# A change to a kernel

A Trainium2 kernel in Tile. Each change is traced through the code before it is run; then its result is given, and at the end why.

## The inputs

From the reference program:

~~~python
D_MODEL = 1024
BATCH = 1
SEQ = 256
DEPTH = 2
MIX_WIDTH = D_MODEL
GDN_HEADS = 4
GDN_HEAD_DIM = 128
GDN_WIDTH = GDN_HEADS * GDN_HEAD_DIM
GDN_CONV = 4
GDN_CHUNK = 64
NSA_HEADS = 8
NSA_KV_HEADS = 2
NSA_HEAD_DIM = 64
NSA_WIDTH = NSA_HEADS * NSA_HEAD_DIM
NSA_KV_WIDTH = NSA_KV_HEADS * NSA_HEAD_DIM
CMP_LEN = 32
CMP_STRIDE = 16
CMP_HIDDEN = 2 * NSA_HEAD_DIM
SEL_BLOCK = 64
N_SELECT = 16
WINDOW = 512
Q_BLOCK = 128
ROPE_THETA = 500000.0
ROT_DIM = NSA_HEAD_DIM // 4
D_FF = 2816
N_ADA = 9
NORM_EPS = 1e-6
IN_SIZES = (3 * GDN_WIDTH, GDN_WIDTH, GDN_HEADS, GDN_HEADS,
            NSA_WIDTH, NSA_KV_WIDTH, NSA_KV_WIDTH, NSA_KV_WIDTH,
            NSA_KV_WIDTH, NSA_KV_WIDTH, NSA_KV_WIDTH, 3 * NSA_HEADS)
IN_WIDTH = sum(IN_SIZES)
kernel_name = "hybrid_gdn_nsa_macaron_adaln"
~~~

The reference program's inputs, by name, type and shape:

~~~text
x: float32 [1, 256, 1024]
c: float32 [1, 1024]
positions: int32 [1, 256]
ada_w: float32 [2, 1024, 9216]
ada_b: float32 [2, 9216]
norm_g: float32 [2, 3, 1024]
ffn_w_in: float32 [2, 2, 1024, 5632]
ffn_w_out: float32 [2, 2, 2816, 1024]
mix_w_in: float32 [2, 1024, 3360]
gdn_conv_w: float32 [2, 4, 1536]
gdn_a_log: float32 [2, 4]
gdn_dt_bias: float32 [2, 4]
gdn_norm_g: float32 [2, 128]
cmp_pe_k: float32 [2, 32, 64]
cmp_w1_k: float32 [2, 2048, 128]
cmp_w2_k: float32 [2, 128, 64]
cmp_pe_v: float32 [2, 32, 64]
cmp_w1_v: float32 [2, 2048, 128]
cmp_w2_v: float32 [2, 128, 64]
nsa_norm_g: float32 [2, 64]
mix_w_out: float32 [2, 1024, 1024]
final_norm_g: float32 [1024]
~~~

## The kernel

This version passes the check below. Parts that the changes do not touch are left out, as marked.

~~~python
from contextlib import ExitStack
import concourse.bass as bass
import concourse.tile as tile
from concourse import mybir
from concourse._compat import with_exitstack
F32 = mybir.dt.float32
F32R = mybir.dt.float32r
BF16 = mybir.dt.bfloat16
I32 = mybir.dt.int32
U8 = mybir.dt.uint8
AF = mybir.ActivationFunctionType
OP = mybir.AluOpType
# ... lines 13 to 15 left out
T = 256
DEPTH = 2
KT = 8
DFF = 2816
NF = 22
# ... lines 21 to 48 left out
def kernel_body(ctx: ExitStack, tc: tile.TileContext, A: dict, out: bass.AP, dbg=None):
    nc = tc.nc
    V, S, G, PE = nc.vector, nc.scalar, nc.gpsimd, nc.tensor
    dbg = dbg or {}
    cst = ctx.enter_context(tc.tile_pool(name="cst", bufs=1))
    wp = ctx.enter_context(tc.tile_pool(name="wp", bufs=1))
    work = ctx.enter_context(tc.tile_pool(name="work", bufs=1))
    hpool = work
    ps = ctx.enter_context(tc.tile_pool(name="ps", bufs=1, space=PSUM))
    def fr(ap):
        return ap.bitcast(F32)
# ... lines 60 to 62 left out
    def acc():
        return ps.tile([128, 512], F32, tag="acc", name="acc", bufs=4)
    def sm():
        return ps.tile([128, 512], F32, tag="sm", name="sm", bufs=4)
# ... lines 67 to 74 left out
    nc.sync.dma_start(early[80:128], dram("norm_g", 0, [[128, 48], [1, 128]]))
    ident = CC[:, C_ID:C_ID + 128]
    U1 = CC[:, C_U:C_U + 128]
    W1 = CC[:, C_W:C_W + 128]
# ... lines 79 to 84 stand in the diff
        items.append(("a", (l, p), None, None))
    def full(raw, shape, pat):
        n = 1
        for s in shape:
            n *= s
        v = raw[:, :n]
        return v.rearrange(f"p ({pat}) -> p {pat}", **dict(zip(pat.split(), shape)))
    def ffn_in_items(l, i):
        for u in range(11):
            def dma(raw, u=u):
                r = full(raw, (8, 2, 256), "k s c")
# ... lines 96 to 98 left out
                            nc.sync.dma_start(r[:, :, s, j * 128:(j + 1) * 128],
                                              dram("ffn_w_in", s * DFF + j * 128, [[2 * DFF, 128], [128 * 2 * DFF, 8], [1, 128]]))
                    return
# ... lines 102 to 109 stand in the diff
            for kh in range(2):
                def dma(raw, u=u, kh=kh):
# ... lines 112 to 119 stand in the diff
            def dma(raw):
# ... lines 121 to 133 stand in the diff
        unit("z", 1536, 512, False)
        def dma(raw):
            r = full(raw, (2, 16, 128), "y k c")
            for y, nm in enumerate("kv"):
                nc.sync.dma_start(r[:, y], dram(f"cmp_w1_{nm}", l * 2048 * 128, [[128, 128], [128 * 128, 16], [1, 128]]))
        items.append(("c", ("cw", l), dma, None))
    def mix_out_items(l):
        for u in range(2):
            def dma(raw, u=u):
                r = full(raw, (8, 512), "k c")
                nc.sync.dma_start(r[:, 0:4], dram("mix_w_out", l * D * D + u * 512, [[D, 128], [128 * D, 4], [1, 512]]))
                for g in range(2):
# ... lines 146 to 153 stand in the diff
        order = []
        for l in range(DEPTH):
            for f in (lambda: ffn_in_items(l, 0), lambda: ffn_out_items(l, 0), lambda: mix_in_items(l),
# ... lines 157 to 165 left out
        for n, l, i, j in plan:
            for h in range(2):
                at.setdefault(n + h, []).append((l, 6 * i + 2 * j + h))
        for n, w in enumerate(ws):
            for p in at.pop(n, []):
                a_item(*p)
# ... lines 172 to 178 stand in the diff
            kind, name, dma, _ = items[st["dma"]]
            raw = wp.tile([128, 4096], F32, tag="raw", name="raw", bufs=RAWB)
            if kind != "a":
                dma(raw)
            else:
                l, p = name
                for h in range(2):
                    nc.sync.dma_start(full(raw, (8, 512), "k c")[:, 4 * h:4 * h + 4],
                                      dram("ada_w", l * D * 9 * D + h * 4 * 128 * 9 * D + p * 512,
                                           [[9 * D, 128], [128 * 9 * D, 4], [1, 512]]))
            st["raw"][st["dma"]] = raw
            st["dma"] += 1
    def produce():
        i, j = st["next"]
        issue_dma()
        kind, name, _, subs = items[i]
        if kind == "c":
            st["whole"] = (name, i, st["raw"][i])
            st["next"] = (i + 1, 0)
            return
        raw = st["raw"][i]
        if kind == "a":
            ada_piece(name, raw)
            j = 0
# ... lines 203 to 210 stand in the diff
            V.tensor_tensor(lw, src, fr(h), op=OP.subtract)
            st["made"].append(((name, j), h, lw))
            n = len(subs)
        if j + 1 < n:
            st["next"] = (i, j + 1)
        else:
            st["next"] = (i + 1, 0)
            del st["raw"][i]
            if "whole" not in st:
                st["done"] = i + 1
            issue_dma()
    def whole(name):
        while "whole" not in st:
            produce()
        assert st["whole"][0] == name
        return st["whole"][2]
    def whole_done():
        i = st.pop("whole")[1]
        st["done"] = st["next"][0]
        issue_dma()
    def more():
        i = st["next"][0]
        return i < len(items) and not ("whole" in st and i >= st["whole"][1] + RAWB)
    def take(name, j):
        while not st["made"]:
            produce()
        key, h, lw = st["made"].pop(0)
        assert key == (name, j), (key, name, j)
        while len(st["made"]) < SPB - 1 and more():
            produce()
        run_deferred()
        return h, lw
    def run_deferred():
        d, st["deferred"] = st["deferred"], []
        for n, f in d:
            if n <= 0:
                f()
            else:
                st["deferred"].append((n - 1, f))
    mod = [cst.tile([128, 72], F32, name=f"mod{l}") for l in range(DEPTH)]
# ... lines 251 to 254 left out
    convw = cst.tile([128, 128], F32, name="convw")
# ... lines 256 to 260 left out
    def late_vectors():
        r = work.tile([128, 2, 128], F32, tag="nsq", name="late", bufs=2)
        G.dma_start(r[0:8, 0], dram("final_norm_g", 0, [[128, 8], [1, 128]]))
        G.dma_start(r[8:10, 0], dram("gdn_norm_g", 0, [[128, 2], [1, 128]]))
        for g in range(2):
            G.dma_start(r[10:12, 0, g * 64:(g + 1) * 64], dram("nsa_norm_g", 0, [[64, 2], [1, 64]]))
        G.dma_start(r[12:44, 0], dram("cmp_pe_k", 0, [[128, 32], [1, 128]]))
        G.dma_start(r[44:116, 0], dram("ada_b", 9 * D, [[128, 72], [1, 128]]))
        G.dma_start(r[0:96, 1], dram("gdn_conv_w", 0, [[128, 96], [1, 128]]))
        G.dma_start(r[96:128, 1], dram("cmp_pe_v", 0, [[128, 32], [1, 128]]))
        q = sm()
        PE.transpose(q[:, 0:116], r[0:116, 0], ident[0:116, 0:116])
        PE.transpose(q[:, 128:256], r[:, 1], ident)
        V.tensor_copy(lcols, q[:, 0:116])
        V.tensor_copy(convw, q[:, 128:256])
# ... lines 276 to 279 left out
    def ada_piece(lp, raw):
        l, p = lp
        r = full(raw, (8, 512), "k c")
        if l == 0 and p < 2:
            q = acc()
            for k in range(8):
                PE.matmul(q[0:1, :], cond[:, k:k + 1], r[:, k], start=(k == 0), stop=(k == 7))
            row = wp.tile([1, 512], F32, tag="adt", name="row")
            S.activation(row, q[0:1, :], AF.Copy)
            q = acc()
            for j in range(4):
                PE.matmul(q[:, j:j + 1], row[0:1, j * 128:(j + 1) * 128], ones[0:1, 0:1], start=True, stop=True)
            V.tensor_add(mod[l][:, 4 * p:4 * p + 4], q[:, 0:4], adab[l][:, 4 * p:4 * p + 4])
            return
        a = wp.tile([128, 512], F32, tag="ada", name="ada", bufs=2)
        V.tensor_scalar(a, r[:, 0], cond[:, 0:1], None, op0=OP.mult)
        for k in range(1, 8):
            V.scalar_tensor_tensor(a, r[:, k], cond[:, k:k + 1], a, op0=OP.mult, op1=OP.add)
        tr = wp.tile([128, 512], F32, tag="adt", name="adt")
        V.transpose(tr, a)
        if p % 2 == 0:
            st["ar"] = wp.tile([128, 2, 16], F32, tag="adr", name="adr", bufs=2)
        V.tensor_reduce(st["ar"][:, p % 2], tr.rearrange("p (c i) -> p c i", i=32), axis=AX.X, op=OP.add)
        if p % 2 == 1:
            ar = st["ar"]
            def fin():
                q = sm()
# ... lines 307 to 313 stand in the diff
    half = cst.tile([128, 8], F32, name="half")
    V.memset(half, -0.5)
    halfp = cst.tile([128, 8], F32, name="halfp")
# ... lines 317 to 322 left out
    def load_x():
        xr = work.tile([128, 2, D], F32, tag="hl", name="xr")
        for b in range(2):
            nc.sync.dma_start(xr[:, b], dram("x", b * 128 * D, [[D, 128], [1, D]]))
        for kk in range(4):
            q = acc()
            for k in range(2):
                for b in range(2):
                    PE.transpose(q[:, k * 256 + b * 128:k * 256 + (b + 1) * 128],
                                 xr[:, b, (2 * kk + k) * 128:(2 * kk + k + 1) * 128], ident)
            S.activation(xT[:, 2 * kk:2 * kk + 2], q.rearrange("p (k t) -> p k t", k=2), AF.Copy)
    nst = {}
# ... lines 335 to 351 stand in the diff
        else:
            sq = work.tile([128, T], F32, tag="nsq", name="nsq", bufs=2)
            S.activation(sq, xT[:, m], AF.Square)
            if last:
                nst["sq"] = sq
            else:
                G.tensor_add(nst["S"], nst["S"], sq)
    def norm_cols():
        q = sm()
        for b in range(2):
            o = q[:, b * 128:(b + 1) * 128]
            PE.matmul(o, nst["S"][:, b * 128:(b + 1) * 128], ones, start=True, stop=False)
            PE.matmul(o, nst["sq"][:, b * 128:(b + 1) * 128], ones, start=False, stop=True)
        v = work.tile([128, 2], F32, tag="nv", name="nv", bufs=2)
        V.tensor_scalar(v, q[:, 0:256:128], 1.0 / D, EPS, op0=OP.mult, op1=OP.add)
        r = work.tile([128, 2], F32, tag="nr", name="nr", bufs=2)
        G.tensor_tensor(r, v, half[:, 0:2], op=OP.pow)
        return r
    def norm_rows():
        r = norm_cols()
        q = sm()
        for b in range(2):
            PE.matmul(q[:, b * 128:(b + 1) * 128], r[:, b:b + 1].to_broadcast([128, 128]), ident, start=True, stop=True)
        return q
    def norm_modulate(l, i):
        with tc.high_priority(offset=PRI):
# ... lines 378 to 451 stand in the diff
                    V.scalar_tensor_tensor(xT[:, m], qs[j][:, 0:256], gate[:, m:m + 1], xT[:, m], op0=OP.mult, op1=OP.add)
                    norm_add(m, m == KT - 1)
    CS = cst.tile([128, 2, 16], F32, name="CS")
    SN = cst.tile([128, 2, 16], F32, name="SN")
    gl = cst.tile([128, DEPTH, 2, 4], F32, name="gl")
    def mix_consts():
        for s in range(7):
            for a in range(2):
                V.tensor_scalar(LM[:, a, s], CC[:, C_LV:C_LV + 128], float((s + 1) * (1 - 2 * a)), None, op0=OP.is_equal)
        for l in range(DEPTH):
            G.dma_start(gl[:, l, 0], dram("gdn_a_log", l * 4, [[0, 128], [1, 4]]))
            G.dma_start(gl[:, l, 1], dram("gdn_dt_bias", l * 4, [[0, 128], [1, 4]]))
        pi = cst.tile([128, 2], I32, name="pi")
        G.dma_start(pi, dram("positions", 0, [[1, 128], [128, 2]]))
        V.tensor_copy(identb, ident)
        V.tensor_scalar(mask_kq, W1, NEG, None, op0=OP.mult)
        up = work.tile([128, 128], F32, tag="nsq", name="up", bufs=2)
        V.tensor_sub(up, U1, ident)
        V.tensor_scalar(mask_qk, up, NEG, None, op0=OP.mult)
        V.tensor_copy(cmask, CC[:, C_CM:C_CM + 128].rearrange("p (b c) -> p b c", b=2))
        pf = cst.tile([128, 2], F32, name="pf")
        V.tensor_copy(pf, pi)
        ang = cst.tile([128, 2, 16], F32, name="ang")
        inv = CC[:, C_INV:C_INV + 8]
        for b in range(2):
            V.tensor_scalar(ang[:, b, 0:8], inv, pf[:, b:b + 1], None, op0=OP.mult)
            V.tensor_copy(ang[:, b, 8:16], ang[:, b, 0:8])
        n = cst.tile([128, 2, 16], F32, name="angn")
        big = 12582912.0
        V.tensor_scalar(n, ang, 0.15915494309189535, None, op0=OP.mult)
        V.tensor_scalar(n[:, :, 8:16], n[:, :, 8:16], 0.25, None, op0=OP.add)
        V.tensor_scalar(n, n, big, None, op0=OP.add)
        V.tensor_scalar(n, n, big, None, op0=OP.subtract)
        import numpy as np
        c1 = 6.28125
        c2 = float(np.float32(int((2 * np.pi - c1) * 2 ** 18) / 2 ** 18))
        c3 = float(np.float32(2 * np.pi - c1 - c2))
        for c in (c1, c2, c3):
            V.scalar_tensor_tensor(ang, n, -c, ang, op0=OP.mult, op1=OP.add)
        V.tensor_scalar(ang[:, :, 8:16], ang[:, :, 8:16], float(np.float32(np.pi / 2)), None, op0=OP.add)
        lim = 3.1415925
        V.tensor_scalar(ang, ang, lim, -lim, op0=OP.min, op1=OP.max)
        sc = cst.tile([128, 2, 16], F32, name="sc")
        S.activation(sc, ang, AF.Sin)
        for b in range(2):
            for h in range(2):
                V.tensor_copy(CS[:, b, 8 * h:8 * h + 8], sc[:, b, 8:16])
# ... lines 499 to 504 stand in the diff
        mix_out(l, *y)
    def mix_body(l, hh, hl, work):
        outer = hpool
        M = {}
# ... lines 509 to 516 left out
        G.memset(vp, 0.0)
        qkv = work.tile([128, 12, T], F32, tag="qkv", name="qkv")
        sz = work.tile([128, 4, T], F32, tag="sz", name="sz")
        def ytiles():
# ... lines 521 to 550 stand in the diff
                S.activation(qn[:, b, 0:4, 0], qs[b][:, 8:264].rearrange("p (r d) -> p r d", r=4), AF.Copy)
# ... lines 552 to 571 stand in the diff
            for b in range(2):
                S.activation(qn[:, b, 3, 1], qs[b][:, 0:64], AF.Copy)
                S.activation(kn[:, b, 0:3].rearrange("p a g d -> p (a g d)"), qs[b][:, 64:448], AF.Copy)
            yield
            qs = nat("n2", 408)
            for b in range(2):
                for g in range(2):
                    V.tensor_copy(vp[:, b, 0, g, g * 64:(g + 1) * 64], qs[b][:, g * 64:(g + 1) * 64])
                    V.tensor_copy(vp[:, b, 1, g, g * 64:(g + 1) * 64], qs[b][:, 256 + g * 64:256 + (g + 1) * 64])
                S.activation(kn[:, b, 3].rearrange("p g d -> p (g d)"), qs[b][:, 128:256], AF.Copy)
                V.tensor_copy(gr[:, b].rearrange("p h c -> p (h c)"), qs[b][:, 384:408])
            M["nat"] = True
            yield
            for j in range(2):
                q = proj_t("z", j)
                S.activation(sz[:, 2 * j:2 * j + 2], q.rearrange("p (h t) -> p h t", h=2), AF.Silu)
                V.tensor_scalar(sz[:, 2 * j:2 * j + 2], sz[:, 2 * j:2 * j + 2], lcols[:, 8 + l:9 + l], None, op0=OP.mult)
                yield
            M["z"] = True
# ... lines 591 to 594 left out
        def beta_g():
            e = small("e1")
            S.activation(e, ba[:, :, 0:4], AF.Exp, scale=-1.0)
            V.tensor_scalar(e, e, 1.0, None, op0=OP.add)
# ... lines 599 to 601 left out
            xa = small("xa")
            V.tensor_tensor(xa, ba[:, :, 4:8], gl[:, l, 1][:, None, :].to_broadcast([128, 2, 4]), op=OP.add)
            ab = small("ab")
            V.scalar_tensor_tensor(ab, xa, -1.0, xa, op0=OP.mult, op1=OP.max)
# ... lines 606 to 615 left out
            for k in range(7, 0, -1):
                V.scalar_tensor_tensor(p, p, 1.0 / (2 * k + 1), s2, op0=OP.add, op1=OP.mult)
            V.scalar_tensor_tensor(p, p, 1.0, s, op0=OP.add, op1=OP.mult)
            V.tensor_scalar(p, p, 2.0, None, op0=OP.mult)
            V.scalar_tensor_tensor(p, xa, 0.0, p, op0=OP.max, op1=OP.add)
            V.scalar_tensor_tensor(gg, p, -1.0, nea[:, None, :].to_broadcast([128, 2, 4]), op0=OP.mult, op1=OP.mult)
        def bc(ap, n):
            return ap[:, :, None].to_broadcast([ap.shape[0], ap.shape[1], n])
        def gdn():
            while not M.get("qkv"):
                yield "wait"
            qT, kT, vT = qkv[:, 0:4], qkv[:, 4:8], qkv[:, 8:12]
            def sums(src, o):
                sq = work.tile([128, 4, T], F32, tag="gm", name="sq")
                S.activation(sq, src, AF.Square)
                for b in range(2):
                    q = sm()
                    for h in range(4):
                        PE.matmul(q[:, h * 128:(h + 1) * 128], sq[:, h, b * 128:(b + 1) * 128], ones, start=True, stop=True)
                    V.tensor_scalar(o[:, b], q[:, 0:512:128], EPS, None, op0=OP.add)
            ss = small("ss")
            sums(kT, ss)
            yield
# ... lines 639 to 642 left out
            G.tensor_tensor(rt.rearrange("p b h -> p (b h)"), ss.rearrange("p b h -> p (b h)"), halfp, op=OP.pow)
            qst = small("qst")
            sums(qT, qst)
            V.tensor_scalar(qst, qst, 128 * EPS, None, op0=OP.mult)
            yield
# ... lines 648 to 654 stand in the diff
                if c == 1:
                    PE.matmul(q, W1, bc(gg[:, 0], 128), start=True, stop=False)
                    PE.matmul(q, ones, gm[:, 1], start=False, stop=True)
                else:
                    PE.matmul(q, W1, gm[:, c // 2], start=True, stop=False)
                    PE.matmul(q, identb, mk, start=False, stop=True)
# ... lines 661 to 667 stand in the diff
                for q, src in ((q1, kT), (q2, qT)):
                    PE.matmul(q[:, 0:256], kT[:, h, 0:128], src[:, h], start=True, stop=True)
                    PE.matmul(q[:, 256:384], kT[:, h, 128:256], src[:, h, 128:256], start=True, stop=True)
                for b in range(2):
                    V.scalar_tensor_tensor(NT[:, b, h], q1[:, 256 * b:256 * b + 128], wneg[:, b, h:h + 1], dec[:, h, 2 * b],
                                           op0=OP.mult, op1=OP.mult)
# ... lines 674 to 680 stand in the diff
                    PE.transpose(q[:, h * 128:(h + 1) * 128], vT[:, h, b * 128:(b + 1) * 128], ident)
                V.tensor_tensor(vs[:, b], q.rearrange("p (h t) -> p h t", h=4), bc(rt[:, b], 128), op=OP.mult)
                yield
            TVP = work.tile([128, 3, 2, 4, 128], F32, tag="qkv", name="TVP")
            Tt, Vt, Pt = TVP[:, 0], TVP[:, 1], TVP[:, 2]
            def lm(a, s):
                return LM[:, a, s][:, None, :].to_broadcast([128, 4, 128])
            for b in range(2):
                G.tensor_copy(Vt[:, b], ident[:, None, :].to_broadcast([128, 4, 128]))
                V.copy_predicated(Vt[:, b], lm(1, 0), NT[:, b])
            for b in range(2):
                q = sm()
                for h in range(4):
                    PE.transpose(q[:, h * 128:(h + 1) * 128], Vt[:, b, h], ident)
                S.activation(Tt[:, b], q.rearrange("p (h t) -> p h t", h=4), AF.Copy)
            yield
            for s in range(1, 7):
                pt = [None, None]
                for b in range(2):
                    q = sm()
# ... lines 701 to 703 left out
                    S.activation(pt[b], q.rearrange("p (h t) -> p h t", h=4), AF.Copy)
                    yield
                for b in range(2):
                    qv = sm()
                    for h in range(4):
                        PE.matmul(qv[:, h * 128:(h + 1) * 128], pt[b][:, h], Vt[:, b, h], start=True, stop=True)
                    if s < 6:
                        qt = sm()
# ... lines 712 to 733 left out
            while not M.get("z"):
                yield "wait"
# ... lines 736 to 756 left out
            for hp in range(2):
                q = sm()
                for c in range(2):
                    for b in range(2):
                        o = c * 256 + b * 128
                        PE.matmul(q[:, o:o + 128], rs[:, b, 2 * hp + c:2 * hp + c + 1].to_broadcast([128, 128]), ident,
                                  start=True, stop=True)
                y = sz[:, 2 * hp:2 * hp + 2]
                yh, yl = ytiles()
                V.tensor_tensor(y, y, q.rearrange("p (h t) -> p h t", h=2), op=OP.mult)
                S.activation(yh[:, 2 * hp:2 * hp + 2], y, AF.Copy)
                V.tensor_tensor(yl[:, 2 * hp:2 * hp + 2], y, fr(yh[:, 2 * hp:2 * hp + 2]), op=OP.subtract)
                show(f"ygdn{l}{hp}", y)
                yield
        def nsa():
            while not M.get("nat"):
                yield "wait"
            ge = work.tile([128, 2, 8, 3], F32, tag="ge", name="ge")
            S.activation(ge, gr, AF.Exp, scale=-1.0)
            V.tensor_scalar(ge, ge, 1.0, None, op0=OP.add)
# ... lines 777 to 779 left out
            def rope(x, nh, b):
                c = CS[:, b][:, None, :].to_broadcast([128, nh, 16])
                s1 = SN[:, b, 0:8][:, None, :].to_broadcast([128, nh, 8])
                s2 = SN[:, b, 8:16][:, None, :].to_broadcast([128, nh, 8])
# ... lines 784 to 787 left out
                V.tensor_tensor(x[:, :, 0:16], a, d, op=OP.add)
            for b in range(2):
                rope(qn[:, b].rearrange("p r g d -> p (r g) d"), 8, b)
# ... lines 791 to 797 stand in the diff
                    for b in range(2):
                        o = c * 256 + b * 128
                        PE.transpose(q[:, o:o + 128], qn[:, b, 2 * rp + c].rearrange("p g d -> p (g d)"), ident)
                V.tensor_copy(qT[:, 2 * rp:2 * rp + 2], q.rearrange("p (r t) -> p r t", r=2))
            KB = work.tile([128, 2, 2, T], F32, tag="KB", name="KB")
            G.memset(KB, 0.0)
            q = acc()
# ... lines 805 to 808 left out
            for g in range(2):
                S.activation(KB[g * 64:(g + 1) * 64, :, g], q[g * 64:(g + 1) * 64].rearrange("p (y t) -> p y t", y=2), AF.Copy)
            yield
            hid = {}
            w1 = full(whole(("cw", l)), (2, 16, 128), "y k c")
            for kind, pe in ((0, r_pe_k(l)), (1, r_pe_v(l))):
                q = acc()
# ... lines 816 to 818 left out
                for g in range(2):
                    for par in range(2):
                        S.activation(a[par * 64:(par + 1) * 64, g], q[g * 64:(g + 1) * 64, par:256:2], AF.Copy)
                blk = work.tile([128, 16, 2, 32], F32, tag="blk", name="blk")
                G.memset(blk, 0.0)
                for g in range(2):
                    src = a[:, g]
                    src = bass.AP(tensor=src.tensor, offset=src.offset, ap=[list(src.ap[0]), [1, 16], [8, 15]])
                    V.tensor_tensor(blk[:, :, g, 0:15], src, pe[:, :, None].to_broadcast([128, 16, 15]), op=OP.add)
                yield
                q = acc()
# ... lines 830 to 852 left out
            scale = 0.125
            ptT = work.tile([128, 2, 512], F32, tag="blk", name="ptT")
            npt = 0
            while not M.get("z"):
                yield "wait"
            yh, yl = ytiles()
            for b in range(2):
# ... lines 860 to 884 left out
                O = ps.tile([128, 512], F32, tag="sm", name="O", bufs=4)
                PE.matmul(O, VC, pct, start=True, stop=False, skip_group_check=True)
                yield
                for r in range(4):
                    banks = [[(0, 0), (1, 0)]] if b == 0 else [[(0, 0), (0, 1)], [(1, 0), (1, 1)]]
                    for bi, parts in enumerate(banks):
                        q = acc()
                        p = work.tile([128, 512], F32, tag="p", name="p", bufs=2)
                        if b == 0:
                            PE.matmul(q, qT[:, r, t], KB[:, :, :, 0:128], start=True, stop=False)
                            mo = q.rearrange("p (x k) -> p x k", x=4)
                            PE.matmul(mo, identb, mask_qk[:, None, :].to_broadcast([128, 4, 128]), start=False, stop=True)
                            ng, w = 4, 128
                        else:
                            PE.matmul(q, qT[:, r, t], KB[:, bi], start=True, stop=False)
                            mo = q.rearrange("p (g k) -> p g k", g=2)[:, :, 128:256]
# ... lines 901 to 924 left out
                        for x in range(4):
# ... lines 926 to 929 left out
                            last = r == 3 and bi == len(banks) - 1 and x == 3
                            PE.matmul(O[:, r * 128:(r + 1) * 128], vp[:, kt, y, g], pt[:, x * 128:(x + 1) * 128], start=False, stop=last,
                                      skip_group_check=True)
                        yield
# ... lines 934 to 936 left out
                S.activation(ov, O, AF.Copy, scale=lcols[:, 10 + l:11 + l])
                q = acc()
                for r in range(4):
                    PE.matmul(q[:, r * 128:(r + 1) * 128], osq[:, r * 128:(r + 1) * 128], BO, start=True, stop=True)
                st_ = work.tile([128, 4, 2], F32, tag="nst", name="nst")
                V.tensor_scalar(st_, q.rearrange("p (r c) -> p r c", r=4)[:, :, 0:2], 1.0 / 64, EPS, op0=OP.mult, op1=OP.add)
                rs = work.tile([128, 8], F32, tag="nrs", name="nrs")
                G.tensor_tensor(rs, st_.rearrange("p r g -> p (r g)"), half, op=OP.pow)
                yield
                rb = work.tile([128, 4, 2, 64], F32, tag="kn", name="nrb")
                V.tensor_copy(rb.rearrange("p r g d -> p (r g) d"), bc(rs, 64))
                q = acc()
                for r in range(4):
                    PE.matmul(q[:, r * 128:(r + 1) * 128], rb[:, r].rearrange("p g d -> p (g d)"), ident, start=True, stop=True)
                V.tensor_tensor(ov, ov, q, op=OP.mult)
                ovv = ov.rearrange("p (r t) -> p r t", r=4)
                S.activation(yh[:, 4:8, t], ovv, AF.Copy)
                V.tensor_tensor(yl[:, 4:8, t], ovv, fr(yh[:, 4:8, t]), op=OP.subtract)
                show(f"ynsa{l}{b}", ov)
                yield
        gens = [main(), gdn(), nsa()]
        while gens:
# ... lines 959 to 962 left out
                    gens.remove(g)
        return M["y"]
    def mix_out(l, yh, yl):
# ... lines 966 to 981 stand in the diff
    def r_pe_v(l):
        return convw[:, 96 + 16 * l:112 + 16 * l]
    early_vectors()
# ... lines 985 to 987 left out
    nst["S"] = work.tile([128, T], F32, tag="nS", name="nS")
    for m in range(KT):
        norm_sq(m, m == KT - 1)
# ... lines 991 to 1008 stand in the diff
        ffn(l, 1)
        show(f"x{l}2", xT)
    for kk in range(4):
        q = acc()
        for b in range(2):
            for k in range(2):
                PE.transpose(q[:, b * 256 + k * 128:b * 256 + (k + 1) * 128],
                             nst["xa"][:, 2 * kk + k, b * 128:(b + 1) * 128], ident)
        nst[kk] = q
    r = norm_cols()
    for b in range(2):
        o = work.tile([128, D], F32, tag="hh" if b else "hl", name="of")
        for kk in range(4):
            S.activation(o[:, kk * 256:(kk + 1) * 256], nst[kk][:, b * 256:(b + 1) * 256], AF.Copy, scale=r[:, b:b + 1])
# ... lines 1023 to 1026 left out
def kernel(**inputs):
# ... lines 1028 to 1039 left out
    o = nc.dram_tensor("out_0_dram", (1, T, D), _mybir.dt.from_np(_np.dtype("float32")), kind="ExternalOutput").ap()
# ... lines 1041 to 1044 left out
~~~

## The check

Each version is built for the chip and then run in the instruction-level simulator with its race detector on. The run must end, and the outputs must be finite and agree with the reference within bounds. A version can fail by a data race, a semaphore race, a deadlock, NaN or inf, wrong values, a read of memory that it has not written, or a refusal by the build. The simulator fills memory that was never written with NaN and refuses most reads of bytes that still belong to an earlier tile. Tile gives a tile its slot at its first write; tiles of one tag take their slots in the order in which the code first writes them, while other ready work may be reordered; a deadlock over slots is found when the kernel is built.

## Change 1, to the kernel above

~~~diff
--- before.py
+++ after.py
@@ -79,6 +79,7 @@
     sel = CC[:, C_SEL:C_SEL + 32]
     BO = CC[:, C_BO:C_BO + 128]
     items = []
+    FO_CUT = ((0, 4), (4, 8), (8, 11))
     def w_item(name, dma, subs):
         items.append(("w", name, dma, subs))
     def a_item(l, p):
@@ -102,8 +103,9 @@
                 for s in range(2):
                     nc.sync.dma_start(r[:, :, s, :], dram("ffn_w_in", (l * 2 + i) * D * 2 * DFF + s * DFF + u * 256,
                                                 [[2 * DFF, 128], [128 * 2 * DFF, 8], [1, 256]]))
-            subs = [(lambda raw, j=j: full(raw, (8, 2, 256), "k s c")[:, :, :, j * 128:(j + 1) * 128], (8, 2, 128), "k s c")
-                    for j in range(2)]
+            order = [(j, h) for j in range(2) for h in range(2)] if u else [(j, h) for h in range(2) for j in range(2)]
+            subs = [(lambda raw, j=j, h=h: full(raw, (8, 2, 256), "k s c")[:, 4 * h:4 * h + 4, :, j * 128:(j + 1) * 128],
+                     (4, 2, 128), "k s c") for j, h in order]
             w_item(("fi", l, i, u), dma, subs)
     def ffn_out_items(l, i):
         for u in range(4):
@@ -112,8 +114,8 @@
                     r = full(raw, (11, 256), "k c")
                     nc.sync.dma_start(r, dram("ffn_w_out", (l * 2 + i) * DFF * D + kh * 11 * 128 * D + u * 256,
                                               [[D, 128], [128 * D, 11], [1, 256]]))
-                subs = [(lambda raw, j=j: full(raw, (11, 256), "k c")[:, :, j * 128:(j + 1) * 128], (11, 128), "k c")
-                        for j in range(2)]
+                subs = [(lambda raw, a=a, b=b: full(raw, (11, 256), "k c")[:, a:b], (b - a, 256), "k c")
+                        for a, b in FO_CUT]
                 w_item(("fo", l, i, u, kh), dma, subs)
     def mix_in_items(l):
         def unit(tag, c0, n, by_k):
@@ -121,13 +123,15 @@
                 nc.sync.dma_start(full(raw, (8, n), "k c"), dram("mix_w_in", l * D * INW + c0,
                                                          [[INW, 128], [128 * INW, 8], [1, n]]))
             if by_k:
-                subs = [(lambda raw, j=j: full(raw, (8, n), "k c")[:, 4 * j:4 * j + 4, :], (4, n), "k c") for j in range(2)]
+                subs = [(lambda raw, j=j: full(raw, (8, n), "k c")[:, 2 * j:2 * j + 2, :], (2, n), "k c") for j in range(4)]
             else:
-                subs = [(lambda raw, j=j: full(raw, (8, n), "k c")[:, :, j * n // 2:(j + 1) * n // 2], (8, n // 2), "k c")
-                        for j in range(2)]
+                order = [(j, h) for h in range(2) for j in range(2)] if tag == "qkv0" else [(j, h) for j in range(2) for h in range(2)]
+                subs = [(lambda raw, j=j, h=h: full(raw, (8, n), "k c")[:, 4 * h:4 * h + 4, j * n // 2:(j + 1) * n // 2],
+                         (4, n // 2), "k c") for j, h in order]
             w_item((tag, l), dma, subs)
+        unit("qkv0", 0, 512, False)
         unit("n0", 2048, 456, True)
-        for u in range(3):
+        for u in range(1, 3):
             unit(f"qkv{u}", 512 * u, 512, False)
         unit("n1", 2048 + 456, 448, True)
         unit("n2", 2048 + 904, 408, True)
@@ -146,8 +150,8 @@
                     nc.sync.dma_start(r[g * 64:(g + 1) * 64, 4:8],
                                       dram("mix_w_out", l * D * D + (512 + g * 256) * D + u * 512,
                                            [[D, 64], [64 * D, 4], [1, 512]]))
-            subs = [(lambda raw, j=j: full(raw, (8, 512), "k c")[:, :, j * 256:(j + 1) * 256], (8, 256), "k c")
-                    for j in range(2)]
+            subs = [(lambda raw, j=j, h=h: full(raw, (8, 512), "k c")[:, 4 * h:4 * h + 4, j * 256:(j + 1) * 256], (4, 256), "k c")
+                    for j in range(2) for h in range(2)]
             w_item(("mo", l, u), dma, subs)
     def build_items():
         nonlocal items
@@ -172,7 +176,7 @@
             items.append(w)
         assert not at
     build_items()
-    RAWB, SPB, PRI = 3, 2, 600
+    RAWB, SPB, PRI = 3, 4, 600
     st = {"dma": 0, "done": 0, "raw": {}, "made": [], "next": (0, 0), "deferred": []}
     def issue_dma(most=RAWB):
         while st["dma"] < len(items) and st["dma"] < st["done"] + most:
@@ -203,8 +207,8 @@
             n = 1
         else:
             view, shape, pat = subs[j]
-            hi = wp.tile([128, 2048], F32R, tag="hi", name="hi", bufs=SPB)
-            lo = wp.tile([128, 2048], F32R, tag="lo", name="lo", bufs=SPB)
+            hi = wp.tile([128, 1024], F32R, tag="hi", name="hi", bufs=SPB)
+            lo = wp.tile([128, 1024], F32R, tag="lo", name="lo", bufs=SPB)
             h, lw = full(hi, shape, pat), full(lo, shape, pat)
             src = view(raw)
             S.activation(h, src, AF.Copy)
@@ -307,7 +311,7 @@
                 for j in range(4):
                     PE.matmul(q[32 * j:32 * j + 32, 0:8], sel, ar.rearrange("p a c -> p (a c)")[:, j::4], start=True, stop=True)
                 V.tensor_add(mod[l][:, 4 * p - 4:4 * p + 4], q[:, 0:8], adab[l][:, 4 * p - 4:4 * p + 4])
-            st["deferred"].append((1, fin))
+            st["deferred"].append((3, fin))
     xT = cst.tile([128, KT, T], F32, name="xT")
     ones = cst.tile([128, 128], F32, name="ones")
     V.memset(ones, 1.0)
@@ -335,17 +339,30 @@
     def norm_begin(l, i):
         if "S" not in nst:
             nst["S"] = work.tile([128, T], F32, tag="nS", name="nS")
-        nst["xa"] = work.tile([128, KT, T], F32, tag="xa", name="xa")
         if l < DEPTH:
             nst["am"] = work.tile([128, 8], F32, tag="am", name="am", bufs=2)
             V.scalar_tensor_tensor(nst["am"], mod[l][:, i * 24 + 8:i * 24 + 16], 1.0, norm_g(l, i), op0=OP.add, op1=OP.mult)
+            nst["xh"] = work.tile([128, KT, T + 2], F32R, tag="xh", name="xh")
+            nst["xl"] = work.tile([128, KT, T + 2], F32R, tag="xl", name="xl")
         else:
             nst["am"] = fin_g
+            nst["xa"] = work.tile([128, KT, T], F32, tag="xh", name="xa")
+    def norm_shift(l, i):
+        sh = mod[l][:, i * 24:i * 24 + 8][:, :, None].to_broadcast([128, 8, 2])
+        xh, xl = nst["xh"][:, :, T:T + 2], nst["xl"][:, :, T:T + 2]
+        S.activation(xh, sh, AF.Copy)
+        V.tensor_tensor(xl, sh, fr(xh), op=OP.subtract)
     def norm_add(m, last=False):
         norm_sq(m, last)
         norm_xa(m)
     def norm_xa(m):
-        S.activation(nst["xa"][:, m], xT[:, m], AF.Copy, scale=nst["am"][:, m:m + 1])
+        am = nst["am"][:, m:m + 1]
+        if "xa" in nst:
+            S.activation(nst["xa"][:, m], xT[:, m], AF.Copy, scale=am)
+        else:
+            xh = nst["xh"][:, m, 0:T]
+            S.activation(xh, xT[:, m], AF.Copy, scale=am)
+            V.scalar_tensor_tensor(nst["xl"][:, m, 0:T], xT[:, m], am, fr(xh), op0=OP.mult, op1=OP.subtract)
     def norm_sq(m, last=False):
         if m == 0:
             S.activation(nst["S"], xT[:, 0], AF.Square)
@@ -378,74 +395,90 @@
             sh = mod[l][:, i * 24:i * 24 + 8]
             q = nst.pop("rb", None) or norm_rows()
             nst.pop("S")
+            rb = work.tile([128, T], F32, tag="rb", name="rb")
+            S.activation(rb, q[:, 0:T], AF.Copy)
             hh = work.tile([128, KT, T], F32R, tag="hh", name="hh")
             hl = work.tile([128, KT, T], F32R, tag="hl", name="hl")
-            xa = nst["xa"]
+            am = nst["am"]
             for k in range(KT):
                 t = work.tile([128, T], F32, tag="nsq", name="nt", bufs=2)
-                V.tensor_tensor(t, xa[:, k], q[:, 0:256], op=OP.mult)
+                V.scalar_tensor_tensor(t, xT[:, k], am[:, k:k + 1], rb, op0=OP.mult, op1=OP.mult)
                 S.activation(hh[:, k], t, AF.Identity, bias=sh[:, k:k + 1])
                 V.scalar_tensor_tensor(hl[:, k], t, sh[:, k:k + 1], fr(hh[:, k]), op0=OP.add, op1=OP.subtract)
+        nst["rbs"] = rb
         return hh, hl
+    def early_mm(o, wh, wl, k):
+        n = T + 2
+        xh, xl = nst["xh"][:, k], nst["xl"][:, k]
+        PE.matmul(o[:, 0:n], wh, xh, start=k == 0, stop=False)
+        PE.matmul(o[:, 0:n], wl, xh, start=False, stop=False)
+        PE.matmul(o[:, 0:n], wh, xl, start=False, stop=k == KT - 1)
     def split_mm(o, wh, wl, xh, xl, first, last):
-        PE.matmul(o, wh, xh, start=first, stop=False)
-        PE.matmul(o, wh, xl, start=False, stop=False)
-        PE.matmul(o, wl, xh, start=False, stop=last)
-    def fast_mm(o, wh, wl, xh, xl, first, last):
         PE.matmul(o, wh, xh, start=first, stop=False, skip_group_check=True)
-        PE.matmul(o, wl, xh, start=False, stop=False, skip_group_check=True)
-        PE.matmul(o, wh, xl, start=False, stop=last, skip_group_check=True)
-    def ffn_act(work, f, q, ah, al):
+        PE.matmul(o, wh, xl, start=False, stop=False, skip_group_check=True)
+        PE.matmul(o, wl, xh, start=False, stop=last, skip_group_check=True)
+    def ffn_act(work, f, g, bias, up, ah, al):
         sg = work.tile([128, T], F32, tag="sg", name="sg", bufs=2)
-        S.activation(sg, q[:, 0:256], AF.Silu)
         av = work.tile([128, T], F32, tag="av", name="av", bufs=2)
-        V.tensor_tensor(av, sg, q[:, 256:512], op=OP.mult)
+        if bias is None:
+            S.activation(sg, g, AF.Silu)
+            V.tensor_tensor(av, sg, up, op=OP.mult)
+        else:
+            S.activation(sg, g, AF.Silu, bias=bias[:, 0:1])
+            V.scalar_tensor_tensor(av, up, bias[:, 1:2], sg, op0=OP.add, op1=OP.mult)
         S.activation(ah[:, f], av, AF.Copy)
         V.tensor_tensor(al[:, f], av, fr(ah[:, f]), op=OP.subtract)
-    def ffn(l, i):
+    def ffn(l, i, between=None):
+        norm_shift(l, 2 * i)
         hh, hl = norm_modulate(l, 2 * i)
         with tc.tile_pool(name="ffp", bufs=1) as fp:
-            ffn_body(l, i, hh, hl, fp)
-    def ffn_body(l, i, hh, hl, work):
+            ffn_body(l, i, hh, hl, fp, between)
+    def ffn_body(l, i, hh, hl, work, between):
         n = 2 * i
         nxt = (l, 1) if i == 0 else (l + 1, 0)
         ah = work.tile([128, NF, T], F32R, tag="ah", name="ah")
         al = work.tile([128, NF, T], F32R, tag="al", name="al")
-        subs = [(u, j) for u in range(11) for j in range(2)]
-        first = []
-        for u, j in subs:
-                w = take(("fi", l, i, u), j)
-                q = acc()
-                f = 2 * u + j
-                if f < 2:
-                    first.append((q, w))
-                    if f == 0:
-                        continue
-                    for k in range(KT):
-                        for qq, (wh, wl) in first:
-                            for s in range(2):
-                                fast_mm(qq[:, s * 256:(s + 1) * 256], wh[:, k, s], wl[:, k, s], hh[:, k], hl[:, k],
-                                        k == 0 and s == 0, k == KT - 1 and s == 1)
-                    for ff in range(2):
-                        ffn_act(work, ff, first[ff][0], ah, al)
-                    continue
-                wh, wl = w
+        qs = [[acc(), sm()] for _ in range(2)]
+        for h in range(2):
+            for j in range(2):
+                wh, wl = take(("fi", l, i, 0), 2 * h + j)
+                for k in range(4):
+                    for s in range(2):
+                        early_mm(qs[j][s], wh[:, k, s], wl[:, k, s], 4 * h + k)
+        rb = nst.pop("rbs")
+        for j in range(2):
+            bias = work.tile([128, 2], F32, tag="fb", name="fb", bufs=2)
+            gu = work.tile([128, 2, T], F32, tag="gu", name="gu", bufs=2)
+            for s in range(2):
+                V.tensor_copy(bias[:, s:s + 1], qs[j][s][:, T:T + 1])
+                V.tensor_tensor(gu[:, s], qs[j][s][:, 0:T], rb, op=OP.mult)
+            ffn_act(work, j, gu[:, 0], bias, gu[:, 1], ah, al)
+        for f in range(2, NF):
+            if between and f in between:
+                between[f]()
+            u, j = f // 2, f % 2
+            q = acc()
+            for h in range(2):
+                wh, wl = take(("fi", l, i, u), 2 * j + h)
                 for s in range(2):
                     o = q[:, s * 256:(s + 1) * 256]
-                    for k in range(KT):
-                        split_mm(o, wh[:, k, s], wl[:, k, s], hh[:, k], hl[:, k], k == 0, k == KT - 1)
-                ffn_act(work, f, q, ah, al)
+                    for k in range(4):
+                        split_mm(o, wh[:, k, s], wl[:, k, s], hh[:, 4 * h + k], hl[:, 4 * h + k],
+                                 h == 0 and s == 0 and k == 0, h == 1 and s == 1 and k == 3)
+            ffn_act(work, f, q[:, 0:256], None, q[:, 256:512], ah, al)
         gate = work.tile([128, 8], F32, tag="gate", name="gate", bufs=2)
         V.tensor_scalar(gate, mod[l][:, n * 24 + 16:n * 24 + 24], 0.5, None, op0=OP.mult)
         norm_begin(*nxt)
         for u in range(4):
             qs = [acc(), acc()]
             for kh in range(2):
-                for j in range(2):
-                    wh, wl = take(("fo", l, i, u, kh), j)
-                    for k in range(11):
-                        f = kh * 11 + k
-                        split_mm(qs[j][:, 0:256], wh[:, k], wl[:, k], ah[:, f], al[:, f], f == 0, f == NF - 1)
+                for c, (a, b) in enumerate(FO_CUT):
+                    wh, wl = take(("fo", l, i, u, kh), c)
+                    for j in range(2):
+                        cs = slice(j * 128, (j + 1) * 128)
+                        for k in range(a, b):
+                            f = kh * 11 + k
+                            split_mm(qs[j][:, 0:256], wh[:, k - a, cs], wl[:, k - a, cs], ah[:, f], al[:, f], f == 0, f == NF - 1)
             with tc.high_priority(offset=PRI):
                 for j in range(2):
                     m = 2 * u + j
@@ -499,6 +532,7 @@
             V.tensor_scalar(SN[:, b, 0:8], sc[:, b, 0:8], -1.0, None, op0=OP.mult)
             V.tensor_copy(SN[:, b, 8:16], sc[:, b, 0:8])
     def token_mix(l):
+        norm_shift(l, 1)
         hh, hl = norm_modulate(l, 1)
         with tc.tile_pool(name="mxp", bufs=1) as mp:
             y = mix_body(l, hh, hl, mp)
@@ -521,30 +555,62 @@
             if "y" not in M:
                 M["y"] = (outer.tile([128, KT, T], F32R, tag="hh", name="yh"), outer.tile([128, KT, T], F32R, tag="hl", name="yl"))
             return M["y"]
+        def shared():
+            if "sh" not in M:
+                M["sh"] = outer.tile([128, 16, 128], F32, tag="xl", name="vq")
+            return M["sh"]
         def nat(tag, n):
             qs = [acc(), acc()]
-            for j in range(2):
+            for j in range(4):
                 wh, wl = take((tag, l), j)
-                for k in range(4):
+                for k in range(2):
                     for b in range(2):
                         t = slice(b * 128, (b + 1) * 128)
-                        split_mm_nat(qs[b][:, :n], hh[:, 4 * j + k, t], hl[:, 4 * j + k, t], wh[:, k], wl[:, k],
-                                     j == 0 and k == 0, j == 1 and k == 3)
+                        kk = 2 * j + k
+                        split_mm_nat(qs[b][:, :n], hh[:, kk, t], hl[:, kk, t], wh[:, k], wl[:, k], kk == 0, kk == KT - 1)
             return qs
         def split_mm_nat(o, xh, xl, wh, wl, first, last):
             PE.matmul(o, xh, wh, start=first, stop=False)
             PE.matmul(o, xh, wl, start=False, stop=False)
             PE.matmul(o, xl, wh, start=False, stop=last)
         def proj_t(tag, j):
-            wh, wl = take((tag, l), j)
             q = acc()
-            for c in range(2):
-                o = q[:, c * 256:(c + 1) * 256]
-                for k in range(KT):
-                    cs = slice(c * 128, (c + 1) * 128)
-                    split_mm(o, wh[:, k, cs], wl[:, k, cs], hh[:, k], hl[:, k], k == 0, k == KT - 1)
+            for h in range(2):
+                wh, wl = take((tag, l), 2 * j + h)
+                for c in range(2):
+                    o = q[:, c * 256:(c + 1) * 256]
+                    for k in range(4):
+                        cs = slice(c * 128, (c + 1) * 128)
+                        split_mm(o, wh[:, k, cs], wl[:, k, cs], hh[:, 4 * h + k], hl[:, 4 * h + k],
+                                 h == 0 and c == 0 and k == 0, h == 1 and c == 1 and k == 3)
             return q
+        def conv(m, fill):
+            cx = work.tile([128, T + 3], F32, tag="cx", name="cx", bufs=2)
+            G.memset(cx[:, 0:3], 0.0)
+            fill(cx[:, 3:])
+            y = qkv[:, m]
+            w = lambda k: convw[:, l * 48 + k * 12 + m:l * 48 + k * 12 + m + 1]
+            V.tensor_scalar(y, cx[:, 0:T], w(0), None, op0=OP.mult)
+            for k in range(1, 4):
+                V.scalar_tensor_tensor(y, cx[:, k:k + T], w(k), y, op0=OP.mult, op1=OP.add)
+            S.activation(y, y, AF.Silu)
         def main():
+            qs = [acc(), sm(), acc(), sm()]
+            for h in range(2):
+                for j in range(2):
+                    wh, wl = take(("qkv0", l), 2 * h + j)
+                    for k in range(4):
+                        for c in range(2):
+                            early_mm(qs[2 * j + c], wh[:, k, c * 128:(c + 1) * 128], wl[:, k, c * 128:(c + 1) * 128], 4 * h + k)
+            rb = nst.pop("rbs")
+            bias = work.tile([128, 4], F32, tag="pb", name="pb")
+            for m in range(4):
+                V.tensor_copy(bias[:, m:m + 1], qs[m][:, T:T + 1])
+                def fill(o, m=m):
+                    V.tensor_tensor(o, qs[m][:, 0:T], rb, op=OP.mult)
+                    S.activation(o, o, AF.Identity, bias=bias[:, m:m + 1])
+                conv(m, fill)
+            yield
             qs = nat("n0", 456)
             for b in range(2):
                 V.tensor_copy(ba[:, b], qs[b][:, 0:8])
@@ -552,20 +618,11 @@
                 S.activation(qn[:, b, 0:3, 1], qs[b][:, 264:456].rearrange("p (r d) -> p r d", r=3), AF.Copy)
             beta_g()
             yield
-            for u in range(3):
+            for u in range(1, 3):
                 for j in range(2):
                     q = proj_t(f"qkv{u}", j)
                     for c in range(2):
-                        m = 4 * u + 2 * j + c
-                        cx = work.tile([128, T + 3], F32, tag="cx", name="cx", bufs=2)
-                        G.memset(cx[:, 0:3], 0.0)
-                        S.activation(cx[:, 3:], q[:, c * 256:(c + 1) * 256], AF.Copy)
-                        y = qkv[:, m]
-                        w = lambda k: convw[:, l * 48 + k * 12 + m:l * 48 + k * 12 + m + 1]
-                        V.tensor_scalar(y, cx[:, 0:T], w(0), None, op0=OP.mult)
-                        for k in range(1, 4):
-                            V.scalar_tensor_tensor(y, cx[:, k:k + T], w(k), y, op0=OP.mult, op1=OP.add)
-                        S.activation(y, y, AF.Silu)
+                        conv(4 * u + 2 * j + c, lambda o: S.activation(o, q[:, c * 256:(c + 1) * 256], AF.Copy))
                     yield
             M["qkv"] = True
             qs = nat("n1", 448)
@@ -648,7 +705,8 @@
             gm = work.tile([128, 2, 4, 128], F32, tag="gm", name="gm")
             for b in range(2):
                 V.tensor_tensor(gm[:, b], U1[:, None, :].to_broadcast([128, 4, 128]), bc(gg[:, b], 128), op=OP.mult)
-            dec = work.tile([128, 4, 3, 128], F32, tag="dec", name="dec")
+            late = outer.tile([128, 16, 128], F32, tag="xh", name="dm")
+            dec = late[:, 0:12].rearrange("p (h c) t -> p h c t", h=4)
             mk = mask_kq[:, None, :].to_broadcast([128, 4, 128])
             for c in range(3):
                 q = sm()
@@ -661,7 +719,7 @@
                 S.activation(dec[:, :, c], q.rearrange("p (h t) -> p h t", h=4), AF.Exp)
                 yield
             NT = work.tile([128, 2, 4, 128], F32, tag="NT", name="NT")
-            MT = work.tile([128, 4, 128], F32, tag="MT", name="MT")
+            MT = late[:, 12:16]
             AT = dec.rearrange("p h c t -> p h (c t)")
             for h in range(4):
                 q1, q2 = sm(), sm()
@@ -674,7 +732,7 @@
                 V.tensor_tensor(MT[:, h], q1[:, 128:256], dec[:, h, 1], op=OP.mult)
                 V.tensor_tensor(AT[:, h], AT[:, h], q2[:, 0:384], op=OP.mult)
                 yield
-            vs = work.tile([128, 2, 4, 128], F32, tag="vs", name="vs")
+            vs = shared()[:, 0:8].rearrange("p (b h) t -> p b h t", b=2)
             for b in range(2):
                 q = sm()
                 for h in range(4):
@@ -791,7 +849,7 @@
                 rope(kn[:, b, 2:4].rearrange("p a g d -> p (a g) d"), 4, b)
                 rope(kn[:, b, 0], 2, b)
             yield
-            qT = work.tile([128, 4, T], F32, tag="qT", name="qT")
+            qT = shared()[:, 8:16].rearrange("p (r b) t -> p r (b t)", r=4)
             for rp in range(2):
                 q = acc()
                 for c in range(2):
@@ -966,16 +1024,19 @@
         norm_begin(l, 2)
         for u in range(2):
             for j in range(2):
-                wh, wl = take(("mo", l, u), j)
                 q = acc()
+                for h in range(2):
+                    wh, wl = take(("mo", l, u), 2 * j + h)
+                    for c in range(2):
+                        cs = slice(c * 128, (c + 1) * 128)
+                        for k in range(4):
+                            split_mm(q[:, c * 256:(c + 1) * 256], wh[:, k, cs], wl[:, k, cs], yh[:, 4 * h + k], yl[:, 4 * h + k],
+                                     h == 0 and c == 0 and k == 0, h == 1 and c == 1 and k == 3)
                 for c in range(2):
                     m = 4 * u + 2 * j + c
-                    o = q[:, c * 256:(c + 1) * 256]
-                    cs = slice(c * 128, (c + 1) * 128)
-                    for k in range(KT):
-                        split_mm(o, wh[:, k, cs], wl[:, k, cs], yh[:, k], yl[:, k], k == 0, k == KT - 1)
                     with tc.high_priority(offset=PRI):
-                        V.scalar_tensor_tensor(xT[:, m], o, mod[l][:, 24 + 16 + m:24 + 17 + m], xT[:, m], op0=OP.mult, op1=OP.add)
+                        V.scalar_tensor_tensor(xT[:, m], q[:, c * 256:(c + 1) * 256], mod[l][:, 24 + 16 + m:24 + 17 + m], xT[:, m],
+                                               op0=OP.mult, op1=OP.add)
                         norm_add(m, m == KT - 1)
     def r_pe_k(l):
         return lcols[:, 12 + 16 * l:28 + 16 * l]
@@ -991,18 +1052,15 @@
     nst["rb"] = norm_rows()
     while st["next"][0] < 2:
         produce()
-    run_deferred()
-    run_deferred()
+    while st["deferred"]:
+        run_deferred()
     norm_begin(0, 0)
     for m in range(KT):
         norm_xa(m)
     while st["next"][0] < 4:
         produce()
     for l in range(DEPTH):
-        ffn(l, 0)
-        if l == 0:
-            late_vectors()
-            mix_consts()
+        ffn(l, 0, {12: late_vectors, 14: mix_consts} if l == 0 else None)
         show(f"x{l}0", xT)
         token_mix(l)
         show(f"x{l}1", xT)
~~~

### Trace

1. Hunks in order.
   - `FO_CUT` is added.
   - `ffn_in_items` goes to four subs of (4,2,128).
   - `ffn_out_items` goes to three subs of up to (4,256).
   - `unit` goes to four subs, and `qkv0` moves first.
   - `mix_out_items` goes to four subs.
   - `SPB` goes 2→4, `hi`/`lo` go 2048→1024 columns, and the deferral count goes 1→3.
   - `norm_begin`/`norm_shift`/`norm_xa` use new tags `xh`, `xl` of [128,8,258].
   - `norm_modulate` uses a new `rb` tile.
   - `early_mm` and a changed `split_mm` appear, `ffn_act` takes a bias, and `between` is added.
   - `token_mix` calls `norm_shift`; `main` gains an early `qkv0`.
   - `dec`/`MT` move into `dm` (tag `xh`), and `vs`/`qT` into `vq` (tag `xl`).
   - `mix_out` loops by halves, and startup runs all deferred work.

2. Sub indices against their users. For u=0 the list is h outer, j inner, so index 2h+j holds (j,h), and `take(..., 2 * h + j)` agrees. For u≥1 the index is 2j+h, and `take(..., 2 * j + h)` agrees. `qkv0` is built h outer and taken as 2h+j. `qkv1`, `qkv2`, `z` and `mo` use 2j+h on both sides. `nat` takes j=0..3 with kk=2j+k, reaching 7. For `fo`, c=2 is (8,11), `wh[:, k - a]` runs 0..2, and f=11+10=21=NF-1 stops. The largest sub is 4·2·128=1024, 4·256=1024 or 2·456=912, so each fits `hi`.

3. Do four `hi`/`lo` slots suffice? `take` pops one and refills `made` to 3, which makes 4 live. Every changed loop emits its matmuls between two takes, so the fifth tile reuses a slot whose readers are already written. The unusual caller is `whole`, which produces without taking. After the last `n2` sub, `made` is z0,z1,z2. If `nsa` then calls `whole`, z3 is produced in the slot of n2.3, whose matmuls are already in the code, and then the `c` item ends the loop. Four made, none held. Taking z1 later leaves z2,z3 and produces mo0.0 in the slot of z0, already read. No cycle over slots follows.

4. Raw slots during `whole`: with cw at index w, `done` stays w, DMAs run to w+2, and `more()` stops at w+3. Only z takes happen until the mix generators end, and the z subs precede cw. `st["raw"][i]` is therefore present for each produced item.

5. Does `fin` now come too late? Before: a piece ahead of sub X was produced in take X-1, went 1→0 there, and fired in take X. Now it is produced in take X-3, goes 3→2, 1, 0, and fires in X. That is the same point. At startup, `while st["deferred"]` needs four rounds and gets them, where two would have left the scale columns unwritten before `norm_begin(0, 0)`. `norm_shift` reads the shift columns directly before `norm_modulate`, which already read them there. The hidden plan is unchanged, and the number of units is too (qkv0, n0, qkv1, qkv2, n1, n2, z). The `adr` tag has 2 slots; a third pair cannot start within three subs, since by the visible `n + h` a pair spans two units.

6. Early arithmetic. `xh+xl` holds am·x in columns 0..255 and the shift in 256 and 257. `early_mm` gives W·(am·x) and W·shift, then `gu = q * rb` and bias = column 256. This equals W·(am·x·r + shift), which is what hh carries. `ffn_act` computes Silu(g+b0) and (up+b1)·sg. In `main`, Identity with the bias comes before the conv; the three zero pad columns are written by `G.memset` and get no bias, as in the projected form. `qs[2*j+c]` becomes m=2j+c, correct.
   Output width 258 fp32 is 1032 bytes, inside one 2 KiB bank. Each VectorE instruction has one PSUM tensor input, and `rb` is in SBUF.

7. Does the split into halves spoil accumulation? In `ffn_body`, middle trip f=10: the first start is at h=0,s=0,k=0. Columns 256:512 begin with start False. The Trainium skill's PSUM page states that the first flag clears the written bits of the whole bank over its quadrants, so the s=1 matmul finds clear bits and overwrites, and then h=1 adds to both. No second start occurs in the bank. Matmuls complete in program order. `split_mm` now skips the group check, so the open half-groups are not refused. `proj_t` and `mix_out` have the same single start. In `fo` each of `qs[j]` is its own bank with starts at f==0 only; the early groups each own a bank.

8. PSUM slots: early phases hold two `acc` and two `sm`. `take` may call `fin`, which asks one `sm`; two remain. `norm_rows` used two before, the second copied out to `rb`. `late_vectors` at f=12 needs one `sm`, with the early ones already read. `gdn` and `nsa` start only after main's first yield, when all four early tiles have their readers written. No circular wait.

9. Shared SBUF tags. `xh`: written by `norm_xa` (0:256) and `norm_shift` (256:258), so all 258 columns are written before `early_mm`. `dm` is first written by the `dec` Exp, after all `early_mm`; the next `xh` is written in `mix_out`, after gdn and nsa end. `vq` holds `vs` in rows 0:8 and `qT` in 8:16; the two rearranges give [2,4,128] and [4,256], disjoint. `dec` takes rows 0:12 (4×3), `MT` 12:16. The last `norm_begin(2, 0)` makes `xa` under tag `xh`, and `"xa" in nst` is true only from there. The final transposes read F32 `xa`, as needed.
   Is `am` stale for hh? `norm_modulate` runs before the next `norm_begin`, so it is the right one. `rb` (one slot) is last read in the early phase, before the next write.

10. Moving `late_vectors` and `mix_consts` into ffn(0,0) puts them before `token_mix(0)`, their first printed users. They use kernel-level `work`/`cst`, and `nsq` holds no pending square at f=12 because the previous norm is finished.

11. Space: kernel-level `work` gains 2·8256-8192+1024=9344 bytes. The mix pool loses 6144+2048+4096+4096=16384, so its peak drops. The ffn pool gains about 4.1 KiB to roughly 53 KiB. The old mix pool's printed tiles (qkv 12288, sz, qn, kn, gm, NT, dec, MT, vs, qT, KB, blk, p and others) exceed 65 KiB, so the ffn side with its 9.1 KiB stays under the former peak.

12. Weighing: indices, slots, accumulation flags and lifetimes all closed. The riskiest new access is the `dm`/`vq` reuse of the `xh`/`xl` slots; it is closed by main emitting all `early_mm` before its first `yield` and by `mix_out` writing the next tiles last. Omitted lines around `whole_done` and the plan leave a small remainder. The forecast is that the version passes.

Verdict before the run: it passes the check (chance of passing: 85 in 100).

### Result

The version passed the check.

## Why change 1 passed

A near version read memory that it had not written, or went out of bounds:

~~~text
RuntimeError: Attempt to read data for sbuf tensor mod0_73 (id: 8) accessed memory that's uninitialized
~~~

From that version to this one:

~~~diff
--- before.py
+++ after.py
@@ -1053,6 +1053,6 @@
     while st["next"][0] < 2:
         produce()
-    run_deferred()
-    run_deferred()
+    while st["deferred"]:
+        run_deferred()
     norm_begin(0, 0)
     for m in range(KT):
~~~

The place that the near version breaks is startup. The change defers each `fin` with `st["deferred"].append((3, fin))`, where the old count was 1. `run_deferred` fires an entry only at `n <= 0`, so count 3 goes 2, 1, 0 and fires in the fourth round. The old count 1 fired in the second.

For pieces 2 and 3 of layer 0, `fin` writes `mod[0]` columns 8 to 15. `norm_begin(0, 0)` reads those columns as `mod[l][:, i * 24 + 8:i * 24 + 16]`. The near version kept two `run_deferred()` calls, so `fin` stood at count 1 and its write came later in the code than that read. Its message names `mod0_73` as uninitialized. The tensor is certain, but the message names no instruction; the scale read in `norm_begin` is likely.

`while st["deferred"]` empties the list whatever the count. The deciding rule comes from the code's counter and the message: a deferred write must be emitted before the code that reads it. In the old kernel two rounds matched count 1. Inside the loops, `SPB` 4 refills `made` to 3, so a piece ahead of sub X still fires in the take of X.

On a chip. No chip run of this version is shown, and a pass in the simulator leaves that open.

The trace in hindsight. The forecast was right. Step 5 decided it: it counted four rounds at startup, said that two would leave the scale columns unwritten before `norm_begin(0, 0)`, and the near run failed on `mod0`.

Step 5 on the `adr` slots and step 4 on raw slots rest partly on the left-out plan. In step 11 the tiles named by name come to 61440 bytes, so "exceed 65 KiB" leans on its "others", some of them in left-out lines. The pass settles for the build that space suffices and no slot cycle exists, and for the simulator that the `xh`/`xl` reuse and the single-start accumulation give right values.

To carry over. When a change alters the countdown of deferred work, count the drain rounds at every place that flushes it by a fixed number of calls, and check that the writes are emitted before their first reader, startup included.
